# A change to a kernel

A Trainium2 kernel in raw Bass. Each change is traced through the code before it is run; then its result is given, and at the end why.

## The inputs

From the reference program:

~~~python
D_MODEL = 1024
BATCH = 1
SEQ = 512
DEPTH = 1
ATTN_HEADS = 8
HEAD_DIM = 64
ATTN_WIDTH = ATTN_HEADS * HEAD_DIM
MOBA_BLOCK = 256
MOBA_TOPK = 3
MOBA_QCHUNK = 128
REL_BUCKETS = 32
REL_MAX_DISTANCE = 2048
GMLP_WIDTH = D_MODEL // 2
GMLP_GROUPS = 8
GMLP_GROUP_DIM = GMLP_WIDTH // GMLP_GROUPS
GMLP_CHUNK = 128
PEER_HEADS = 8
PEER_NKEYS = 128
PEER_EXPERTS = PEER_NKEYS * PEER_NKEYS
PEER_QDIM = 128
PEER_HALF = PEER_QDIM // 2
PEER_TOPK = 16
PEER_TOKCHUNK = 128
IN_WIDTH = 3 * ATTN_WIDTH + 2 * GMLP_WIDTH + 2 * D_MODEL
NORM_EPS = 1e-6
NEG_INF = -1e30
kernel_name = "hybrid_moba_gmlp_peer_block"
_drawn_inputs = setup_inputs
def setup_inputs(seed: int = 0) -> dict:
    key = jax.random.key(seed)
    ks = jax.random.split(key, 24)
    f32 = jnp.float32
    L = DEPTH
    def nrm(k, shape, scale):
        return jax.random.normal(k, shape, f32) * scale
    return {
        "x": nrm(ks[0], (BATCH, SEQ, D_MODEL), 1.0),
        "c": nrm(ks[1], (BATCH, D_MODEL), 1.0),
        "ada_w": nrm(ks[2], (L, D_MODEL, 6 * D_MODEL), 0.5 * D_MODEL ** -0.5),
        "ada_b": nrm(ks[3], (L, 6 * D_MODEL), 0.02),
        "pre_g1": 1.0 + nrm(ks[4], (L, D_MODEL), 0.02),
        "post_g1": 1.0 + nrm(ks[5], (L, D_MODEL), 0.02),
        "w_in": nrm(ks[6], (L, D_MODEL, IN_WIDTH), D_MODEL ** -0.5),
        "gmlp_ln_g": 1.0 + nrm(ks[7], (L, GMLP_WIDTH), 0.02),
        "gmlp_ln_b": nrm(ks[8], (L, GMLP_WIDTH), 0.02),
        "gmlp_w_s": nrm(ks[9], (L, GMLP_GROUPS, GMLP_CHUNK, GMLP_CHUNK), GMLP_CHUNK ** -0.5),
        "gmlp_b_s": 1.0 + nrm(ks[10], (L, GMLP_GROUPS, GMLP_CHUNK), 0.02),
        "rel_bias": nrm(ks[11], (REL_BUCKETS, ATTN_HEADS), 0.5),
        "w_branch_attn": nrm(ks[12], (L, ATTN_WIDTH, D_MODEL), ATTN_WIDTH ** -0.5),
        "w_branch_gmlp": nrm(ks[13], (L, GMLP_WIDTH, D_MODEL), GMLP_WIDTH ** -0.5),
        "w_out": nrm(ks[14], (L, D_MODEL, D_MODEL), D_MODEL ** -0.5),
        "pre_g2": 1.0 + nrm(ks[15], (L, D_MODEL), 0.02),
        "post_g2": 1.0 + nrm(ks[16], (L, D_MODEL), 0.02),
        "peer_w_query": nrm(ks[17], (L, D_MODEL, PEER_HEADS * PEER_QDIM), D_MODEL ** -0.5),
        "peer_sub_keys": nrm(ks[18], (L, 2, PEER_NKEYS, PEER_HALF), PEER_HALF ** -0.5),
        "peer_u": nrm(ks[19], (L, PEER_EXPERTS, D_MODEL), D_MODEL ** -0.5),
        "peer_v": nrm(ks[20], (L, PEER_EXPERTS, D_MODEL), D_MODEL ** -0.5),
    }
def setup_inputs(seed=0):
    import zlib
    import numpy as np
    out = dict(_drawn_inputs(seed))
    spreads = {}
    factors = {'gmlp_ln_g': 3.466, 'gmlp_ln_b': 3.648, 'gmlp_b_s': 2.87, 'post_g2': 8.0}
    for name, (base, spread) in spreads.items():
        noise = np.random.default_rng([zlib.crc32(name.encode()), seed]).standard_normal(out[name].shape)
        drawn = base * np.exp(spread * noise) if base else spread * noise
        out[name] = jnp.asarray(drawn.astype(out[name].dtype))
    for name, factor in factors.items():
        out[name] = (out[name] * factor).astype(out[name].dtype)
    return out
~~~

## The kernel

This version passes the check below. Parts that the changes do not touch are left out, as marked.

~~~python
from contextlib import ExitStack
import math
import numpy as np
import concourse.bass as bass
from concourse import mybir
P = 128
D = 1024
S = 512
NT = S // P
KD = D // P
HALF = 512
H, DH = 8, 64
AW = H * DH
GW = D // 2
G, GD = 8, 64
BUCKETS, MAX_DIST = 32, 2048
PH, NK, QD = 8, 128, 128
TOPK = 16
EPS = 1e-6
# ... lines 20 to 27 left out
N_ADA, N_IN = 6 * D // HALF, (3 * AW + 2 * GW + 2 * D) // HALF
# ... lines 29 to 32 left out
SLOT = {block: (n + 1) % 2 for n, block in enumerate(BLOCKS[:N_IN])}
SLOT |= {("branch", 0): 0, ("branch", 1): 1, ("out", 0): 2, ("out", 1): 0}
TURN = {block: sum(SLOT[other] == SLOT[block] for other in BLOCKS[:n]) for n, block in enumerate(BLOCKS)}
# ... lines 36 to 38 left out
PAIR_NO = {pair: p for p, pair in enumerate(PAIRS)}
# ... lines 40 to 57 left out
DT = NT - 1
EX = P // 2
DS = DT * P - EX
STEP = 4
N_STEP = NK // STEP
# ... lines 63 to 82 left out
FROM = [sum((i1 - i0) * nj for i0, i1, nj in PIECES[:n]) for n in range(4)]
# ... lines 84 to 87 left out
OWN, SPLIT = NT - 1, NT - 2
# ... lines 89 to 108 left out
def place(jobs, some):
    for n, job in enumerate(jobs):
# ... lines 111 to 147 left out
BESIDE = [("sc", 2, q) for q in range(4)] + [("pq", 3, f) for f in range(2)] \
    + [("sc", 3, q) for q in range(4)] + [("kT", t) for t in range(1, DT)]
# ... lines 150 to 157 left out
NORM_NO = {norm: n + 1 for n, norm in enumerate(NORMS)}
def build(nc, x, c, ada_w, ada_b, rows_g, w_in, ln_gb, w_s, b_s, rel, w_branch, w_out, w_query, keys,
  u_exp, u_by_key, v_exp, hot, ident_in, anti_in, out):
    bias_dram = nc.dram_tensor("bias_scratch", [H, 2 * S], F32, kind="Internal").ap()
    ctx = ExitStack()
    with ctx:
        def sb(name, shape, dt=F32):
            return ctx.enter_context(nc.sbuf_tensor(name, shape, dt))
        def sem(name):
            return ctx.enter_context(nc.semaphore(name))
        base_byte = -(-nc.sbuf_base // 64) * 64
        def at(name, kb, shape, dt=F32):
            t = nc.alloc_sbuf_tensor_at(name, shape, dt, offset=base_byte + int(kb * 1024))
            return t[tuple(slice(None) for _ in shape)]
        xr = at("xr", 0, [P, NT, D])
        gate2 = at("gate2", 16, [P, D])
        sums = at("sums", 20, [P, 2, HALF])
# ... lines 175 to 181 left out
        nat = at("nat", 35.5, [P, NT, D])
        bias = at("bias", 35.5, [P, H, S])
        w_hi = [at(f"w_hi{r}", kb, [P, 2, HALF], F32R) for r, kb in enumerate((51.5, 55.5, 12))]
        mods3 = at("mods3", 59.5, [P, 3, D])
        ring = at("ring", 71.5, [P, RING, KD, HALF])
        ring_lo = at("ring_lo", 71.5, [P, 2, KD, HALF], F32R)
# ... lines 188 to 196 left out
        ada_third = at("ada_third", 143.5, [P, KD, HALF])
        va = at("va", 151.5, [P, NT, S])
        zu = at("zu", 159.5, [P, NT, S])
        junk = at("junk", 159.5, [P, D])
# ... lines 201 to 204 left out
        ga = at("ga", 175.5, [P, NT, D])
        gains = at("gains", 0, [P, 3, D])
        ada_blk = at("ada_blk", 175.5, [P, 2, KD, HALF])
        gg = at("gg", 191.5, [P, NT, D])
        h2_own = at("h2_own", 20, [P, D])
        pqT = at("pqT", 24, [P, PH, P])
        acc0 = at("acc0", 28, [P, D])
        skb = at("skb", 32, [P, 2 * NK])
        junk2 = at("junk2", 87.5, [P, D])
        picks = [at(f"picks{t}", kb, [P, 3, P]) for t, kb in enumerate((99.5, 101, 177, 175.5))]
        h2T = at("h2T", 119.5, [P, KD, S])
        wq = at("wq", 135.5, [P, 2, KD, HALF])
# ... lines 217 to 221 left out
        halves_span = [at(f"halves{n}", kb, [P, kbs * 256]) for n, (kb, kbs) in enumerate(((35.5, 8), (167.5, 24), (135.5, 8)))]
# ... lines 223 to 228 left out
        expd = [at(f"expd{e}", kb, [P, P]) for e, kb in enumerate((91.5, 103, 108.5, 174.5))]
        h2 = [at(f"h2_{t}", kb, [P, D]) for t, kb in enumerate((183.5, 187.5, 183.5))] + [h2_own]
        scores = at("scores", 191.5, [P, 2, PH, 2 * NK])
        early, late = (at(f"lists{e}", kb, [P, 1280]) for e, kb in enumerate((92, 103.5)))
# ... lines 233 to 245 left out
        h2x = at("h2x", 203.5, [P, D])
# ... lines 247 to 249 left out
        first_hot1 = [at(f"first_hot1_{r}", kb, [P, 4, P]) for r, kb in enumerate((109.5, 111.5))]
        first_hot2 = [at(f"first_hot2_{r}", kb, [P, 4, P]) for r, kb in enumerate((113.5, 115.5))]
        apart = at("apart", 117.5, [P, 4, P])
        late_apart = at("late_apart", 28, [P, 4, P])
        hot1 = [at(f"hot1_{r}", kb, [P, 4, P]) for r, kb in enumerate((163.5, 165.5, 167.5, 169.5))]
        hot2 = [at(f"hot2_{r}", kb, [P, 4, P]) for r, kb in enumerate((24, 26, 171.5, 32))]
        lane_i = at("lane_i", 174.5, [P, P], mybir.dt.int32)
        lane = at("lane", 175, [P, P])
        staged = [at("staged0", 35.5, [P, NK, P]), at("staged1", 99.5, [P, NK, P]), at("staged2", 67.5, [P, NK, EX])]
        u_raw = at("u_raw", 35.5, [P, STEP, KD, P])
        v_raw = at("v_raw", 51.5, [P, STEP, D])
        w_row = at("w_row", 131.5, [P, STEP, DS])
        u_hi = at("u_hi", 137.5, [P, 2, KD, P], F32R)
        u_lo = at("u_lo", 145.5, [P, 2, KD, P], F32R)
        v_hi = at("v_hi", 153.5, [P, 2, D], F32R)
        v_lo = at("v_lo", 161.5, [P, 2, D], F32R)
        gel = at("gel", 169.5, [P, 2, DS])
        gated = at("gated", 172.5, [P, 2, DS])
        g_both = at("g_both", 177, [P, 2, DS, 2], F32R)
        u_rows = [at(f"u_rows{s}", 99.5 + 4 * s, [P, D]) for s in range(ROWS)]
        v_rows = [at(f"v_rows{s}", kb, [P, D]) for s, kb in enumerate((0, 4, 8, 12, 123.5, 127.5))]
        x_back = at("x_back", 35.5, [P, NT, D])
        u_early = [at(f"u_early{s}", 4 * s, [P, KD, P]) for s in range(4)]
        a_out = [at(f"a_out{s}", 28 + 1.25 * s, [P, DS]) for s in range(3)]
        a_early = at("a_early", 32.5, [P, DS])
        h2T_kept = at("h2T_kept", 0, [P, KD, DS])
        gel_begun = [at(f"gel_begun{c}", 12 + 1.25 * c, [P, DS]) for c in range(BEGUN)]
        acc_x = at("acc_x", 24, [P, D])
# ... lines 278 to 288 stand in the diff
            return gate2[:, :] if row == 5 else mods3[:, row - 2, :]
        def cols(a, n=1):
            return small[:, a:a + n]
        sumsq, ms, rstd = (lambda k, t: cols(4 * k + t)), (lambda k, t: cols(16 + 4 * k + t)), \
            (lambda k, t: cols(32 + 4 * k + t))
        mhalf = cols(48)
        one = cols(49)
        four_picks = small[:, 216:224].rearrange("p (a j) -> p a j", a=2)
        bs = cols(52, G)
        bn, mv = (lambda t: cols(60 + 6 * t, 6)), (lambda t: cols(84 + 2 * t, 2))
        v_ms, v_rstd = (lambda t: cols(92 + t)), (lambda t: cols(96 + t))
        mx, nmx, rsum, rinv = (lambda h, i: cols(100 + 4 * (h % 4) + i)), (lambda h, i: cols(116 + 4 * (h % 4) + i)), \
            (lambda h, i: cols(132 + 4 * (h % 4) + i)), (lambda h, i: cols(148 + 4 * (h % 4) + i))
        ccol, ecol, scol = cols(164, KD), cols(172, KD), cols(180, KD)
        rel_sb = small[0:BUCKETS + 1, 188:188 + H]
        shift_col, scale_col = small[:, 216:224], small[:, 224:232]
        ada_b_col, gain1_col = small[:, 232:248], small[:, 248:256]
        def prob(h, i):
            at = [0, 128, 384, 768][i]
            return probs[:, h % 2, at:at + P * (i + 1)]
        banks = [ctx.enter_context(nc.psum_tensor(f"bank{i}", [P, HALF], F32)) for i in range(8)]
        bank_full = [sem(f"bank_full{i}") for i in range(8)]
        bank_free = [sem(f"bank_free{i}") for i in range(8)]
# ... lines 312 to 328 left out
        x_in = [sem(f"x_in{t}") for t in range(NT)]
        c_in, col_in, gains_in, ident_landed, ln_in, ws_in, bs_in = (
            sem(n) for n in ("c_in", "col_in", "gains_in", "ident_landed", "ln_in", "ws_in", "bs_in"))
        ada_b2_in = sem("ada_b2_in")
        ada_in = [[sem(f"ada_in{r}_{half}") for half in range(2)] for r in range(3)]
        hot_in, rel_in, rel_mask, bias_out, bias_in, keys_in = (
            sem(n) for n in ("hot_in", "rel_in", "rel_mask", "bias_out", "bias_in", "keys_in"))
        blk_in = [[sem(f"blk_in{r}_{half}") for half in range(2)] for r in range(RING)]
        w_hi_done, w_lo_done, pairs_used, h_scaled, h_hi_done, h_lo_done, xn_ready = (
            sem(n) for n in ("w_hi_done", "w_lo_done", "pairs_used", "h_scaled", "h_hi_done", "h_lo_done", "xn_ready"))
        ya_copied, ya_hi_done, ya_lo_done, yg_copied, yg_hi_done, yg_lo_done = (
            sem(n) for n in ("ya_copied", "ya_hi_done", "ya_lo_done", "yg_copied", "yg_hi_done", "yg_lo_done"))
        cond_exp, cond_ready, sq_ready, rstd_ready, pool_const, pool_chain, dve_chain = (
            sem(n) for n in ("cond_exp", "cond_ready", "sq_ready", "rstd_ready", "pool_const", "pool_chain",
                             "dve_chain"))
        v_var, v_rs, v_normed, ws_masked, yg_ready, max_ready, exp_ready, p_ready = (
            sem(n) for n in ("v_var", "v_rs", "v_normed", "ws_masked", "yg_ready", "max_ready",
                             "exp_ready", "p_ready"))
        merged, x_new, h2_ready, idx_ready = (sem(n) for n in ("merged", "x_new", "h2_ready", "idx_ready"))
        wq_in, expd_ready, h2_hi_done, h2_lo_done, picks_ready, hot1_act, hot2_pool, hots_dve, apart_done = (
            sem(n) for n in ("wq_in", "expd_ready", "h2_hi_done", "h2_lo_done", "picks_ready", "hot1_act",
                             "hot2_pool", "hots_dve", "apart_done"))
        w_full, w_staged, picks_copied = sem("w_full"), sem("w_staged"), sem("picks_copied")
        picked, merge_read, own_gelu_done = (
            sem(n) for n in ("picked", "merge_read", "own_gelu_done"))
        w_stored = [sem(f"w_stored{i}") for i in range(2)]
        w_upper_stored = sem("w_upper_stored")
        x_saved, x_returned = sem("x_saved"), sem("x_returned")
        u_raw_in, v_raw_in, w_row_in = ([sem(f"{n}{q}") for q in range(STEP)]
                                        for n in ("u_raw_in", "v_raw_in", "w_row_in"))
        u_hi_done, u_lo_done, v_hi_done, v_lo_done, a_full, gel_done, gated_done, g_hi_done, g_lo_done, v_done = (
            sem(n) for n in ("u_hi_done", "u_lo_done", "v_hi_done", "v_lo_done", "a_full", "gel_done",
                             "gated_done", "g_hi_done", "g_lo_done", "v_done"))
        y_full, y_squared, y_normed = sem("y_full"), sem("y_squared"), sem("y_normed")
        h2x_in, ex_ready, ex_in, ex_placed = (sem(n) for n in ("h2x_in", "ex_ready", "ex_in", "ex_placed"))
        fold_ready, parts_copied, folded = sem("fold_ready"), sem("parts_copied"), sem("folded")
        idx_u_set, idx_v_set, u_rows_in, v_rows_in, u_rows_used, v_rows_used = (
            [sem(f"{n}{part}") for part in range(ROWS // PART)]
            for n in ("idx_u_set", "idx_v_set", "u_rows_in", "v_rows_in", "u_rows_used", "v_rows_used"))
        coef_tick, acc_tick = sem("coef_tick"), sem("acc_tick")
# ... lines 369 to 375 stand in the diff
        DS_GROUPS = P // 4
        ALL_GROUPS = DS // 4
        v_rows_by = v_exp.rearrange("(i b) d -> b i d", b=NK)
        class Blocks:
            def __init__(self, array, axis):
                self.array, self.axis = array, axis
            def __getitem__(self, b):
                at_b = slice(b, b + 1) if isinstance(b, int) else bass.ds(b, 1)
                if self.axis == 0:
                    return self.array[at_b].rearrange("o p n -> (o p) n")
                if self.axis == 2:
                    return self.array[:, :, at_b].rearrange("p t o n -> p (t o) n")
                return self.array[:, at_b].rearrange("p o n -> p (o n)")
        a_dram = nc.dram_tensor("a_scratch", [N_RUN, P, DS], F32, kind="Internal").ap()
        u_blocks, v_blocks, w_rows, a_blocks = Blocks(u_by_key, 0), Blocks(v_rows_by, 0), Blocks(w_dram, 2), Blocks(a_dram, 0)
        def early_landed(k):
            return x_in[k % 4], 32 + 16 * (k // 4 + 1)
        def pair_done(eng, p):
            jobs, _, last = jobs_of(p)
            if last:
                multiplied(eng, jobs[-1])
            else:
                eng.wait_ge(pairs_used, sum(not jobs_of(r)[2] for r in range(p + 1)))
# ... lines 399 to 406 left out
        def ada_landed(eng, b, half):
            r, turn_of = ada_place(ADA_ORDER.index(b))
            eng.wait_ge(ada_in[r][half], 16 * (turn_of + 1))
            return ada_rows(ADA_ORDER.index(b))
        sources = {"ada": ada_w, "in": w_in, "branch": w_branch, "out": w_out}
        def w_src(kind, b):
            return sources[kind][:, b * HALF:(b + 1) * HALF].rearrange("(k p) n -> p k n", p=P)
        block = ctx.enter_context(nc.Block())
        @block.sync
        def _(sp):
            sp.dma_start(ccol, c).then_inc(c_in, 16)
            sp.dma_start(ident[:, :], ident_in).then_inc(ident_landed, 16)
            sp.dma_start(col_src[0:16, :], ada_b[0:2 * D].rearrange("(r p) -> r p", p=P)).then_inc(col_in, 16)
            sp.dma_start(col_src[16:24, :], rows_g[0:D].rearrange("(r p) -> r p", p=P)).then_inc(col_in, 16)
# ... lines 421 to 423 left out
            def load(block, half):
# ... lines 425 to 429 left out
                rows = slice(4 * half, 4 * half + 4)
                sp.dma_start(ring[:, SLOT[block], rows], w_src(*block)[:, rows]).then_inc(blk_in[SLOT[block]][half], 16)
            def load_ada(b):
                n = ADA_ORDER.index(b)
# ... lines 434 to 436 left out
                for half in range(2):
                    rows = slice(4 * half, 4 * half + 4)
# ... lines 439 to 450 left out
            sp.dma_start(mods3[:, :, :].rearrange("p a d -> p (a d)"),
                         ada_b[2 * D:5 * D].partition_broadcast(P)).then_inc(ada_b2_in, 16)
            sp.dma_start(gate2, ada_b[5 * D:6 * D].partition_broadcast(P)).then_inc(ada_b2_in, 16)
# ... lines 454 to 456 left out
            sp.dma_start(gains[:, :, :].rearrange("p a d -> p (a d)"),
                         rows_g[D:4 * D].partition_broadcast(P)).then_inc(gains_in, 16)
# ... lines 459 to 470 left out
            for b in range(2):
                sp.dma_start(wq[:, b], w_query[:, b * HALF:(b + 1) * HALF].rearrange("(k p) n -> p k n", p=P))\
# ... lines 473 to 511 left out
            for half in range(2):
                rows, cut = slice(half * EX, (half + 1) * EX), slice(half * EX, (half + 1) * EX)
# ... lines 514 to 524 left out
            sp.wait_ge(w_stored[1], 16)
            for q in range(STEP):
                load_gates(q, q)
            def refill(n, c):
                b, q = n * RUN + c, c % STEP
                sp.wait_ge(v_lo_done, b + 1)
                sp.wait_ge(gated_done, b + 1)
                if is_ahead(c + STEP):
                    sp.dma_start(a_early, a_blocks[n + (c + STEP) // RUN]).then_inc(a_early_in, 16)
                else:
                    load_units(q, b + STEP)
                load_values(q, b + STEP)
                load_gates(q, b + STEP)
            sp.wait_ge(a_saved, 16 * N_RUN)
            with sp.Fori(0, N_RUN - 1) as n:
                for place in range(RUN):
                    refill(n, place)
            for place in range(RUN - STEP):
                refill(N_RUN - 1, place)
# ... lines 544 to 555 stand in the diff
        def _(pool):
            chain = [0]
            def link(ins):
                chain[0] += 1
                ins.then_inc(pool_chain, 1)
                pool.wait_ge(pool_chain, chain[0])
            def norm(k, t):
                pool.wait_ge(sq_ready, NORM_NO[k, t])
                link(pool.tensor_scalar(ms(k, t), sumsq(k, t), 1.0 / D, EPS, ALU.mult, ALU.add))
                pool.tensor_tensor(rstd(k, t), ms(k, t), mhalf, ALU.pow).then_inc(rstd_ready, 1)
            pool.memset(rel_sb, NEG).then_inc(rel_mask, 1)
            link(pool.memset(mhalf, -0.5))
            for t in range(NT):
                norm(0, t)
            stored(pool, ("ext", 0), ("ext", 1))
            pool.dma_start(bias_dram, ext).then_inc(bias_out, 16)
            pool.wait_ge(bias_out, 16)
            multiplied(pool, *group("xT"))
            pool.wait_ge(chunks_summed, 6)
            pool.dma_start(bias, bass.AP(bias_dram.tensor, 0, [[1, P], [2 * S, H], [1, S]])).then_inc(bias_in, 16)
# ... lines 576 to 580 left out
            for t in range(NT):
                pool.wait_ge(v_var, t + 1)
                link(pool.tensor_scalar(v_ms(t), mv(t)[:, 1:2], 1.0, EPS, ALU.mult, ALU.add))
                pool.tensor_tensor(v_rstd(t), v_ms(t), mhalf, ALU.pow).then_inc(v_rs, 1)
# ... lines 585 to 589 left out
            link(pool.iota(lane_i, pattern=[[1, P]], base=0, channel_multiplier=0))
# ... lines 591 to 593 left out
            def gather(n, part, table, rows, ix, ix_set, landed):
                slots = slice(part * PART, (part + 1) * PART)
                at_n = slice(n, n + 1) if isinstance(n, int) else bass.ds(n, 1)
# ... lines 597 to 607 left out
            def gate_rows(n, g, to, token, some):
# ... lines 609 to 622 left out
                for j in some:
                    ins = pool.tensor_scalar(to[:, j], lane, four[:, 0, j:j + 1], four[:, 1, j:j + 1],
                                             ALU.is_equal, ALU.mult)
# ... lines 626 to 640 left out
            multiplied(pool, *group("h2T"))
            pool.wait_ge(idx_ready, 1)
            pool.wait_ge(w_stored[1], 16)
            for part in range(2):
                gather_u(0, part)
            pool.wait_ge(x_saved, 16 * NT)
            pool.wait_ge(a_early_full, N_RUN)
            pool.wait_ge(a_full, BEGUN)
            gather_v(0, 0)
            pool.wait_ge(gated_done, BEGUN)
            gather_v(0, 1)
            def next_rows(n):
                for part in range(2):
                    pool.wait_ge(u_rows_used[part], n + 1)
                    pool.nop().then_inc(pool_passed, 1)
                    gather_u(n + 1, part)
                for part in range(2):
                    pool.wait_ge(v_rows_used[part], n + 1)
                    pool.nop().then_inc(pool_passed, 1)
# ... lines 660 to 673 stand in the diff
            def start(*job):
                if PLACES[job][1]:
                    pe.wait_ge(free(*job), PLACES[job][1])
                return bank(*job)
            def full(last, *job):
                last.then_inc(bank_full[PLACES[job][0]], 1)
            def product(job, pairs):
                o = start(*job)
                for k, (a, b) in enumerate(pairs):
                    last = pe.matmul(o[:, :], a, b, start=(k == 0), stop=(k == len(pairs) - 1))
                full(last, *job)
            def transposes(job, blocks):
                o = start(*job)
                for k, a in enumerate(blocks):
                    last = pe.transpose(o[:, k * P:(k + 1) * P], a, ident[:, :])
                full(last, *job)
            pe.wait_ge(hot_in, 16)
            pe.wait_ge(rel_in, 16)
            for f in range(2):
                o = start("ext", f)
                full(pe.matmul(o[0:H, :], rel_sb, hot_sb[:, f * HALF:(f + 1) * HALF], start=True, stop=True),
# ... lines 695 to 703 left out
            def columns(b):
                n = ADA_ORDER.index(b)
# ... lines 706 to 711 left out
            def pair(p, some=range(4)):
# ... lines 713 to 725 left out
                for j, job in enumerate(jobs):
                    if j not in some:
                        continue
                    o = start(*job) if first else bank(*job)
                    cut = slice(j * P, (j + 1) * P)
                    for c in range(2):
# ... lines 732 to 736 left out
                        for n, (a, b) in enumerate(terms):
# ... lines 738 to 743 left out
            def logits(m, some):
                for i in some:
                    w = P * (i + 1)
                    o = [start("s", 2 * m + e, i) for e in range(2)]
                    for e in range(2):
                        rows = slice(DH * e, DH * e + DH)
# ... lines 750 to 761 left out
            for p in range(4, 22):
                pair(p)
                b = ada_behind(p)
                if b is not None:
                    n = ADA_ORDER.index(b)
# ... lines 767 to 789 left out
            def values(m):
                stored(pe, *[("pT", 2 * m + e, i) for e in range(2) for i in range(NT)])
                o = [start("pv", 2 * m + e) for e in range(2)]
                for j in range(NT):
                    for e in range(2):
                        h, rows = 2 * m + e, slice(DH * e, DH * e + DH)
# ... lines 796 to 971 left out
            def second(n, c):
# ... lines 973 to 977 left out
                for f in range(2):
                    o, half = banks[2 * (DT - 1) + f][:, :], slice(f * HALF, (f + 1) * HALF)
                    pe.matmul(o, both, v_hi[:, r, half], start=is_first, stop=False)
                    last = pe.matmul(o, both, v_lo[:, r, half], start=False, stop=is_last)
                if is_last:
                    last.then_inc(y_full, 1)
                for t in range(DT - 1):
                    hi, lo = (g_both[:, r, t * P:(t + 1) * P, a] for a in range(2))
                    for f in range(2):
                        o, half = banks[2 * t + f][:, :], slice(f * HALF, (f + 1) * HALF)
# ... lines 988 to 990 left out
                    if is_last:
                        last.then_inc(y_full, 1)
# ... lines 993 to 1011 left out
            pe.wait_ge(v_rows_used[1], N_STEP)
            for f in range(2):
                half = slice(f * HALF, (f + 1) * HALF)
                pe.matmul(banks[6 + f][EX:P, :], fold[:, 1], acc_x[:, half], start=True, stop=True)
                pe.wait_ge(parts_copied, f + 1)
                pe.matmul(banks[6 + f][0:EX, :], fold[:, 0], y_parts[:, half], start=True, stop=True).then_inc(folded, 1)
        @block.scalar
        def _(act):
# ... lines 1020 to 1023 left out
            def squares(k, t, a, spare):
                if NT * k + t:
                    act.wait_ge(sq_ready, NT * k + t)
                act.activation(spare, a, ACT.Square, accum_out=sumsq(k, t)).then_inc(sq_ready, 1)
# ... lines 1028 to 1032 left out
            for f in range(2):
                o = take(act, "ext", f)
                act.activation(ext[:, f * HALF:(f + 1) * HALF], o[0:H, :], ACT.Copy).then_inc(free("ext", f), 1)
# ... lines 1036 to 1078 left out
            def gates(b):
                gate, f = (ga, b - 5) if b < 7 else (gg, b - 7)
                for j in range(4):
                    o = take(act, "in", b, j)
                    act.activation(gate[:, j, f * HALF:(f + 1) * HALF], o[:, :], ACT.Tanh, scale=0.5)\
                        .then_inc(free("in", b, j), 1)
            def soft(m, some=range(NT)):
                for i in some:
                    for h in (2 * m, 2 * m + 1):
                        act.wait_ge(max_ready, in_order(h, i))
                        act.activation(prob(h, i), prob(h, i), ACT.Exp, bias=nmx(h, i), accum_out=rsum(h, i))\
# ... lines 1090 to 1110 left out
            for m in range(H // 2):
# ... lines 1112 to 1122 left out
                for h in (2 * m, 2 * m + 1):
                    rows = slice(DH * (h % 2), DH * (h % 2) + DH)
# ... lines 1125 to 1134 left out
                if m < 2:
                    half = slice(2 * m, 2 * m + 2)
# ... lines 1137 to 1147 left out
            def mixer_half(t, f):
                o = take(act, "y", t, f)
                act.activation(nat[:, t, f * HALF:(f + 1) * HALF], o[:, :], ACT.Copy).then_inc(free("y", t, f), 1)
# ... lines 1151 to 1155 left out
            def squares_of(k, t, a, spare):
                act.wait_ge(sq_ready, sq[0])
                act.activation(spare, a, ACT.Square, accum_out=sumsq(k, t)).then_inc(sq_ready, 1)
# ... lines 1159 to 1224 left out
            def stage(g, r, t, at_token):
                act.wait_ge(w_full, g + 1)
                o = banks[6 + r][:, :].rearrange("p (t b) -> p b t", t=4)
                tokens = slice(at_token, at_token + 4) if isinstance(at_token, int) else bass.ds(at_token, 4)
# ... lines 1229 to 1243 left out
            def first_hots(g):
# ... lines 1245 to 1249 left out
                for j in range(4):
                    at_t = slice(4 * g + j, 4 * g + j + 1)
# ... lines 1252 to 1321 left out
            def half_gates(n, c):
                j, q = n * RUN + c, c % STEP
                at_j = slice(j, j + 1) if isinstance(j, int) else bass.ds(j, 1)
# ... lines 1325 to 1341 left out
                act.activation(g_both[:, r, :, 0], gated[:, r], ACT.Copy).then_inc(g_hi_done, 1)
                if not isinstance(b, int) or b + 1 < NK:
                    half_gates(n, c + 1)
                    v_high(n, c + 1)
            def own_gelu(n):
                act.wait_ge(u_rows_used[1], n + 1)
                act.activation(dots_gelu, dots, ACT.Gelu_apprx_tanh).then_inc(own_gelu_done, 1)
            v_high(0, 0)
            act.wait_ge(w_staged, ALL_GROUPS)
            half_gates(0, 0)
            for c in range(1, BEGUN):
                gelu_begun(c)
            def run(n):
                for c in range(RUN):
                    block_step(n, c)
                    first_rows = isinstance(n, int) and n == 0 and c < STEP
                    if c % STEP == (2 if first_rows else 1):
                        own_gelu(n * (RUN // STEP) + c // STEP)
            run(0)
# ... lines 1361 to 1382 stand in the diff
            def link(ins):
                chain[0] += 1
                ins.then_inc(dve_chain, 1)
                dve.wait_ge(dve_chain, chain[0])
            dve.wait_ge(cond_exp, 1)
            link(dve.tensor_scalar(scol, ecol, 1.0, None, ALU.add))
            link(dve.reciprocal(scol, scol))
            link(dve.tensor_tensor(scol, scol, ccol, ALU.mult))
            dve.memset(ones, 1.0).then_inc(cond_ready, 1)
            o = take(dve, "colT")
            dve.tensor_copy(ada_b_col[:, 0:KD], o[:, 0:KD])
            dve.tensor_scalar(ada_b_col[:, KD:2 * KD], o[:, KD:2 * KD], 1.0, None, ALU.add)
            dve.tensor_copy(gain1_col, o[:, 2 * KD:3 * KD]).then_inc(free("colT"), 1)
            stored(dve, ("colT",))
            def plus_bias(b):
                o = take(dve, "ada", b)
                half = mod(b // 2)[:, (b % 2) * HALF:(b % 2 + 1) * HALF]
                dve.tensor_tensor(half, o[:, :], half, ALU.add).then_inc(free("ada", b), 1)
            def with_gain(row):
                n, one, by = {2: (0, 0.0, ALU.add), 4: (1, 1.0, ALU.add), 5: (2, math.sqrt(D), ALU.mult)}[row]
                stored(dve, ("ada", 2 * row), ("ada", 2 * row + 1))
                dve.wait_ge(gains_in, 16)
                dve.scalar_tensor_tensor(mod(row), mod(row), one, gains[:, n], by, ALU.mult).then_inc(mods_ready, 1)
            def chunks(b):
                n = ADA_ORDER.index(b)
# ... lines 1408 to 1412 left out
                ins = dve.tensor_scalar(s, w[:, 0, :], scol[:, 0:1], None, ALU.mult)
                for k in range(1, KD):
                    link(ins)
                    if k == 4:
                        ada_landed(dve, b, 1)
                    ins = dve.scalar_tensor_tensor(s, w[:, k, :], scol[:, k:k + 1], s, ALU.mult, ALU.add)
                ins.then_inc(chunks_summed, 1)
            def column(b):
                o = take(dve, "col", b)
                at_b = slice(4 * (b % 2), 4 * (b % 2) + 4)
                if b < 2:
                    link(dve.tensor_tensor(shift_col[:, at_b], o[:, 0:4], ada_b_col[:, 0:KD][:, at_b], ALU.add))
                else:
                    link(dve.tensor_tensor(scale_col[:, at_b], o[:, 0:4], ada_b_col[:, KD:2 * KD][:, at_b], ALU.add))
                    link(dve.tensor_tensor(scale_col[:, at_b], scale_col[:, at_b], gain1_col[:, at_b], ALU.mult))
                dve.nop().then_inc(free("col", b), 1)
            def rows_scaled(q):
                for k in (2 * q, 2 * q + 1):
                    ins = dve.tensor_scalar(xnT[:, k], xnT[:, k], scale_col[:, k:k + 1], shift_col[:, k:k + 1],
                                            ALU.mult, ALU.add)
                ins.then_inc(h_scaled, 1)
            def rows_low(q):
                dve.wait_ge(h_hi_done, q + 1)
                dve.wait_ge(h_scaled, q + 1)
                two = slice(2 * q, 2 * q + 2)
                dve.tensor_tensor(hT_lo[:, two], xnT[:, two], hT_hi[:, two].bitcast(F32), ALU.subtract)\
                    .then_inc(h_lo_done, 1)
            def low(p):
                block, q = PAIRS[p]
                two = slice(2 * q, 2 * q + 2)
# ... lines 1443 to 1445 left out
            def zv_spread(t):
                stored(dve, ("in", 4, t))
                link(dve.bn_stats(bn(t), zv[:, t, :]))
                dve.bn_aggr(mv(t), bn(t)).then_inc(v_var, 1)
            def zv_normed(t):
                dve.wait_ge(v_rs, t + 1)
                link(dve.tensor_scalar(zv[:, t, :], zv[:, t, :], mv(t)[:, 0:1], v_rstd(t), ALU.subtract, ALU.mult))
                link(dve.tensor_tensor(zv[:, t, :], zv[:, t, :], ln_row[:, 0, :], ALU.mult))
                dve.tensor_tensor(zv[:, t, :], zv[:, t, :], ln_row[:, 1, :], ALU.add).then_inc(v_normed, 1)
# ... lines 1455 to 1501 left out
            for q in range(4):
                o = take(dve, "mix", q)
                for e in range(2):
                    g = 2 * q + e
                    u = zu[:, :, g * GD:(g + 1) * GD]
                    ins = dve.scalar_tensor_tensor(u, o[:, e * 256:(e + 1) * 256].rearrange("p (n c) -> p n c", n=NT),
                                                   bs[:, g:g + 1], u, ALU.add, ALU.mult)
# ... lines 1509 to 1511 left out
            def biased(m, some=range(NT)):
                if m and 0 in some:
                    multiplied(dve, *[("pT", 2 * m - 2 + e, i) for e in range(2) for i in range(NT)])
                for i, h in [(i, 2 * m + e) for i in some for e in range(2)]:
                    o = take(dve, "s", h, i)
                    w = P * (i + 1)
                    link(dve.tensor_tensor_reduce(out=prob(h, i), in0=o[:, 0:w], in1=bias[:, h, w - 1::-1], scale=1.0,
                                                  scalar=LOWEST, op0=ALU.add, op1=ALU.max, accum_out=mx(h, i)))
                    dve.nop().then_inc(free("s", h, i), 1)
                    dve.tensor_scalar(nmx(h, i), mx(h, i), -1.0, None, ALU.mult).then_inc(max_ready, 1)
            def normed(h):
                for i in range(NT):
                    dve.wait_ge(exp_ready, in_order(h, i))
                    link(dve.reciprocal(rinv(h, i), rsum(h, i)))
                    dve.tensor_scalar(prob(h, i), prob(h, i), rinv(h, i), None, ALU.mult).then_inc(p_ready, 1)
# ... lines 1527 to 1534 left out
            for m in range(H // 2):
# ... lines 1536 to 1547 left out
                if m < 2:
                    half = slice(2 * m, 2 * m + 2)
# ... lines 1550 to 1553 left out
            def attention_gated(f):
                cut = slice(f * HALF, (f + 1) * HALF)
                for t in range(NT):
                    o = take(dve, "ba", t, f)
                    dve.scalar_tensor_tensor(ga[:, t, cut], ga[:, t, cut], 1.0, o[:, :], ALU.add, ALU.mult)\
                        .then_inc(free("ba", t, f), 1)
            def merge(f):
                cut = slice(f * HALF, (f + 1) * HALF)
                for t in range(NT):
                    o = take(dve, "bg", t, f)
                    dve.scalar_tensor_tensor(gg[:, t, cut], gg[:, t, cut], 1.0, o[:, :], ALU.add, ALU.mult)\
                        .then_inc(free("bg", t, f), 1)
                    stored(dve, ("ba", t, f), ("bg", t, f))
                    dve.tensor_tensor(ga[:, t, cut], ga[:, t, cut], gg[:, t, cut], ALU.add).then_inc(merged, 1)
# ... lines 1568 to 1578 left out
            def x_step(t):
                dve.wait_ge(rstd_ready, NORM_NO[1, t])
                dve.wait_ge(x_in[t], 32)
                link(dve.scalar_tensor_tensor(nat[:, t, :], nat[:, t, :], rstd(1, t), mod(2), ALU.mult, ALU.mult))
                dve.tensor_tensor(xr[:, t, :], xr[:, t, :], nat[:, t, :], ALU.add).then_inc(x_new, 1)
            def h2_step(t):
                rows = h2[t]
                dve.wait_ge(rstd_ready, NORM_NO[2, t])
                link(dve.scalar_tensor_tensor(rows, xr[:, t, :], rstd(2, t), mod(4), ALU.mult, ALU.mult))
                dve.tensor_tensor(rows, rows, mod(3), ALU.add).then_inc(h2_ready, 1)
# ... lines 1589 to 1594 left out
            def pick(t):
# ... lines 1596 to 1620 left out
                for lo, hi, (i0, i1, nj) in zip(FROM, FROM[1:], PIECES):
                    shape = [P, PH, i1 - i0, nj]
                    by_side = top.rearrange("p (h a) k -> p h a k", a=2)
                    ins = dve.tensor_tensor(
                        cands[:, :, lo:hi].rearrange("p h (i j) -> p h i j", j=nj),
                        by_side[:, :, 0, i0:i1].unsqueeze(3).to_broadcast(shape),
                        by_side[:, :, 1, 0:nj].unsqueeze(2).to_broadcast(shape), ALU.add)
# ... lines 1628 to 1665 left out
                tick(dve.scalar_tensor_tensor(i_of, place[:, 2], -float(PAST), place[:, 1], ALU.add, ALU.max))
                settled()
                tick(dve.scalar_tensor_tensor(i_of, place[:, 0], float(8 - FROM[2]), i_of, ALU.add, ALU.max))
                settled()
                tick(dve.tensor_scalar(first, i_of, 4.0, float(4 * PAST), ALU.mult, ALU.add))
                settled()
                tick(dve.scalar_tensor_tensor(first, i_of, float(FROM[2] - 8), first, ALU.add, ALU.min))
                settled()
                tick(dve.scalar_tensor_tensor(first, i_of, float(TOPK), first, ALU.mult, ALU.min))
# ... lines 1675 to 1681 left out
                for half in range(2):
                    sides = slice(PH * half, PH * half + PH)
# ... lines 1684 to 1694 left out
                for half in range(2):
                    rows = slice(4 * TOPK * half, 4 * TOPK * half + 4 * TOPK)
# ... lines 1697 to 1700 left out
            def divide(t):
                dve.wait_ge(expd_ready, t + 1)
                heads = expd[t].rearrange("p (h k) -> p h k", h=PH)
                tick(dve.tensor_reduce(esum, heads, AX, ALU.add))
# ... lines 1705 to 1707 left out
                dve.tensor_tensor(picks[t][:, 2, :].rearrange("p (h k) -> p h k", h=PH), heads,
                                  einv.unsqueeze(2).to_broadcast([P, PH, TOPK]), ALU.mult).then_inc(picks_ready, 1)
# ... lines 1710 to 1722 left out
            tick(dve.scalar_tensor_tensor(starts.bitcast(U32), picks[SPLIT][:, 0, :], float(NK), picks[SPLIT][:, 1, :],
                                          ALU.mult, ALU.add))
            settled()
            dve.nop().then_inc(ex_ready, 1)
            by_four = [picks[OWN][:, a].rearrange("p (n s) -> p n s", s=GRP) for a in range(3)]
            mine = (slice(0, 3, 2), slice(0, 2)), (slice(4, 6), slice(2, 4))
            for to, of in mine:
                ins = dve.scalar_tensor_tensor(idx_by[:, :, to], by_four[0][:, :, of], float(NK), by_four[1][:, :, of],
                                               ALU.mult, ALU.add)
# ... lines 1732 to 1742 left out
            def four_groups(m):
                for r in range(4):
# ... lines 1745 to 1749 left out
                    for j in range(4 - POOL_ROWS[r]):
                        token = bass.ds(m * 16 + (4 * r + j), 1)
                        ins = dve.tensor_scalar(hot2[r][:, j], lane, picksT[:, 1, token], picksT[:, 2, token],
                                                ALU.is_equal, ALU.mult)
# ... lines 1754 to 1770 left out
            link(dve.memset(acc0, 0.0))
# ... lines 1772 to 1781 left out
            def block_step(n, c):
# ... lines 1783 to 1785 left out
                dve.tensor_tensor(gated[:, r], gel_begun[c] if begun_early(n, c) else gel[:, r], w_row[:, q], ALU.mult)\
# ... lines 1787 to 1796 left out
            def own(n, q):
# ... lines 1798 to 1800 left out
                if q < 2:
                    dve.wait_ge(u_rows_in[part], n * rows_in + rows_in)
                    for s in slots:
                        ins = dve.scalar_tensor_tensor(u_rows[s], u_rows[s], 1.0, h2x if s in EXTRA else h2_own,
                                                       ALU.mult, ALU.mult, accum_out=dots[:, s:s + 1])
# ... lines 1806 to 1808 left out
                if q == 2:
                    dve.wait_ge(own_gelu_done, n + 1)
                    if after_first:
                        dve.wait_ge(v_rows_used[1], n)
                    at_n = slice(n, n + 1) if isinstance(n, int) else bass.ds(n, 1)
                    dve.tensor_tensor(coef, dots_gelu, gate_by[:, at_n].rearrange("p o s -> p (o s)"), ALU.mult)\
# ... lines 1815 to 1817 left out
                for s in slots:
                    into = acc_x if s in EXTRA else acc0
# ... lines 1820 to 1827 left out
                    elif s == 4:
                        dve.wait_ge(v_rows_used[0], n + 1)
                    elif s == 5:
                        dve.wait_ge(acc_tick, n * 4 + 4)
                    ins = dve.scalar_tensor_tensor(into, v_rows[s], coef[:, s:s + 1], into, ALU.mult, ALU.add)
                    ins.then_inc(v_rows_used[part] if s % PART == PART - 1 else acc_tick, 1)
# ... lines 1834 to 1841 left out
                    own(n * (RUN // STEP) + c // STEP, c % STEP)
                    next_values(n, c)
            block_step(0, 0)
            next_values(0, 0)
            block_step(0, 1)
            own(0, 0)
            next_values(0, 1)
            block_step(0, 2)
            own(0, 1)
            next_values(0, 2)
            block_step(0, 3)
            own(0, 2)
            own(0, 3)
            next_values(0, 3)
            two = ident.rearrange("p (t a) -> p t a", a=2)
            dve.tensor_tensor(fold[:, 0], two[:, :, 0], two[:, :, 1], ALU.add)
            dve.tensor_tensor(fold[:, 1], ident[:, 0:EX], ident[:, EX:P], ALU.add).then_inc(fold_ready, 1)
            blocks(0, range(STEP, RUN))
            with dve.Fori(1, N_RUN - 1) as n:
# ... lines 1861 to 1880 stand in the diff
    from concourse.bass_utils import run_bass_kernel_spmd
    a = np.asarray
    half = QD // 2
    keys = np.zeros((QD, 2 * NK), np.float32)
    for side in range(2):
        keys[side * half:(side + 1) * half, side * NK:(side + 1) * NK] = a(peer_sub_keys)[0, side].T
    arrays = {
        "x": a(x), "c": a(c)[0].reshape(KD, P).T, "ada_w": a(ada_w)[0], "ada_b": a(ada_b)[0],
        "rows_g": np.concatenate([a(pre_g1)[0], a(post_g1)[0], a(pre_g2)[0], a(post_g2)[0]]),
        "w_in": a(w_in)[0], "ln_gb": np.stack([a(gmlp_ln_g)[0], a(gmlp_ln_b)[0]]),
        "w_s": a(gmlp_w_s)[0].transpose(2, 0, 1), "b_s": a(gmlp_b_s)[0].T, "rel": a(rel_bias),
        "w_branch": np.concatenate([a(w_branch_attn)[0], a(w_branch_gmlp)[0]]), "w_out": a(w_out)[0],
        "w_query": a(peer_w_query)[0], "keys": keys, "u_exp": a(peer_u)[0],
        "u_by_key": a(peer_u)[0].reshape(NK, NK, KD, P).transpose(1, 3, 2, 0).reshape(NK, P, KD * NK),
        "v_exp": a(peer_v)[0],
        "hot": bucket_onehot(), "ident_in": np.eye(P, dtype=np.float32),
        "anti_in": np.eye(P, dtype=np.float32)[::-1],
    }
    arrays = {k: np.ascontiguousarray(v) for k, v in arrays.items()}
    nc = bacc.Bacc("TRN2", target_bir_lowering=False, num_devices=1)
    args = [nc.dram_tensor(k, list(v.shape), F32, kind="ExternalInput").ap() for k, v in arrays.items()]
    out = nc.dram_tensor("out", [1, S, D], F32, kind="ExternalOutput").ap()
    build(nc, *args, out)
    return run_bass_kernel_spmd(nc, [arrays], core_ids=[0]).results[0]["out"]
~~~

## The check

Each version is built for the chip and then run in the instruction-level simulator with its race detector on. The run must end, and the outputs must be finite and agree with the reference within bounds. A version can fail by a data race, a semaphore race, a deadlock, NaN or inf, wrong values, a read of memory that it has not written, or a refusal by the build. The simulator fills memory that was never written with NaN and refuses most reads of bytes that still belong to an earlier tile.

## Change 1, to the kernel above

~~~diff
--- before.py
+++ after.py
@@ -278,11 +278,16 @@
         fold = at("fold", 32, [P, 2, EX])
         y_out = at("y_out", 99.5, [P, DT, D])
         y_parts = at("y_parts", 111.5, [P, D])
-        junk3 = at("junk3", 115.5, [P, D])
+        y_own = at("y_own", 119.5, [P, D])
+        own_junk = at("own_junk", 67.5, [P, D])
+        y_junk = at("y_junk", 71.5, [P, DT, D])
         tiny = small[:, 224:256]
         idx_u, idx_v = tiny[:, 0:ROWS].bitcast(U32), tiny[:, ROWS:2 * ROWS].bitcast(U32)
         dots, dots_gelu, coef = (tiny[:, n * ROWS:(n + 1) * ROWS] for n in (2, 3, 4))
         y_sq, y_rstd = tiny[:, 0:7], tiny[:, 7:11]
+        ENDS = [0, OWN, 1, 2]
+        def squared(t):
+            return sum(1 if e == OWN else 2 for e in ENDS[:ENDS.index(t) + 1])
         def y_bank(t, f):
             return (banks[2 * t + f] if t < DT - 1 else banks[6 + f])[:, :]
         def mod(row):
@@ -369,7 +374,7 @@
         a_early_full, a_copied, a_saved, a_early_in = (
             sem(n) for n in ("a_early_full", "a_copied", "a_saved", "a_early_in"))
         chunks_summed, mods_ready = sem("chunks_summed"), sem("mods_ready")
-        out_ready, out_stored = sem("out_ready"), sem("out_stored")
+        out_ready, out_stored, y_scaled = sem("out_ready"), sem("out_stored"), sem("y_scaled")
         dve_tick, pool_passed, scores_read = sem("dve_tick"), sem("pool_passed"), sem("scores_read")
         w_dram = nc.dram_tensor("w_scratch", [P, SPLIT, NK, P], F32, kind="Internal").ap()
         x_dram = nc.dram_tensor("x_scratch", [S, D], F32, kind="Internal").ap()
@@ -544,12 +549,14 @@
             sp.wait_ge(u_lo_done, split(N_RUN, 0))
             for t in range(NT):
                 sp.dma_start(x_back[:, t, :], x_dram[t * P:(t + 1) * P, :]).then_inc(x_returned, 16)
-            sp.wait_ge(out_ready, 1)
-            sp.dma_start(out[0, OWN * P:(OWN + 1) * P, :], acc0).then_inc(out_stored, 16)
-            for t in range(DT):
+            for t in ENDS:
+                if t == OWN:
+                    sp.wait_ge(out_ready, squared(OWN))
+                    sp.dma_start(out[0, OWN * P:(OWN + 1) * P, :], y_own).then_inc(out_stored, 16)
+                    continue
                 for f in range(2):
                     half = slice(f * HALF, (f + 1) * HALF)
-                    sp.wait_ge(out_ready, 2 * t + f + 2)
+                    sp.wait_ge(out_ready, squared(t) + f - 1)
                     sp.dma_start(out[0, t * P:(t + 1) * P, half], y_out[:, t, half]).then_inc(out_stored, 16)
             sp.wait_ge(out_stored, 16 * (2 * DT + 1))
         @block.gpsimd
@@ -660,14 +667,14 @@
                     gather_v(n + 1, part)
             with pool.Fori(0, N_STEP - 1) as n:
                 next_rows(n)
-            pool.wait_ge(y_squared, 1)
-            link(pool.tensor_scalar(y_sq[:, 2 * DT:2 * DT + 1], y_sq[:, 2 * DT:2 * DT + 1], 1.0, D * EPS,
-                                    ALU.mult, ALU.add))
-            pool.tensor_tensor(y_rstd[:, DT:DT + 1], y_sq[:, 2 * DT:2 * DT + 1], mhalf, ALU.pow).then_inc(y_normed, 1)
-            for t in range(DT):
-                pool.wait_ge(y_squared, 2 * t + 3)
-                a, b = (y_sq[:, 2 * t + f:2 * t + f + 1] for f in range(2))
-                link(pool.tensor_scalar(a, a, b, D * EPS, ALU.add, ALU.add))
+            for t in ENDS:
+                pool.wait_ge(y_squared, squared(t))
+                if t == OWN:
+                    a = y_sq[:, 2 * DT:2 * DT + 1]
+                    link(pool.tensor_scalar(a, a, 1.0, D * EPS, ALU.mult, ALU.add))
+                else:
+                    a, b = (y_sq[:, 2 * t + f:2 * t + f + 1] for f in range(2))
+                    link(pool.tensor_scalar(a, a, b, D * EPS, ALU.add, ALU.add))
                 pool.tensor_tensor(y_rstd[:, t:t + 1], a, mhalf, ALU.pow).then_inc(y_normed, 1)
         @block.tensor
         def _(pe):
@@ -1361,22 +1368,27 @@
             with act.Fori(1, N_RUN - 1) as n:
                 run(n)
             run(N_RUN - 1)
-            act.wait_ge(v_rows_used[1], N_STEP)
             act.wait_ge(sq_ready, sq[0])
-            act.activation(junk3, acc0, ACT.Square, accum_out=y_sq[:, 2 * DT:2 * DT + 1]).then_inc(y_squared, 1)
+            def squares_at_end(t):
+                if t == OWN:
+                    act.wait_ge(v_rows_used[1], N_STEP)
+                    act.activation(own_junk, acc0, ACT.Square, accum_out=y_sq[:, 2 * DT:2 * DT + 1]).then_inc(y_squared, 1)
+                    return
+                for f in range(2):
+                    if t == DT - 1:
+                        act.wait_ge(folded, f + 1)
+                    act.activation(y_junk[:, t, f * HALF:(f + 1) * HALF], y_bank(t, f), ACT.Square,
+                                   accum_out=y_sq[:, 2 * t + f:2 * t + f + 1]).then_inc(y_squared, 1)
             act.wait_ge(y_full, 1)
             for f in range(2):
                 act.activation(y_parts[:, f * HALF:(f + 1) * HALF], banks[2 * (DT - 1) + f][:, :], ACT.Copy)\
                     .then_inc(parts_copied, 1)
-            for t in range(DT):
-                if t < DT - 1:
-                    act.wait_ge(y_full, t + 2)
-                for f in range(2):
-                    if t == DT - 1:
-                        act.wait_ge(folded, f + 1)
-                    act.wait_ge(y_squared, 2 * t + f + 1)
-                    act.activation(junk3[:, 0:HALF], y_bank(t, f), ACT.Square,
-                                   accum_out=y_sq[:, 2 * t + f:2 * t + f + 1]).then_inc(y_squared, 1)
+            act.wait_ge(y_full, 2)
+            squares_at_end(0)
+            squares_at_end(OWN)
+            act.wait_ge(y_full, 3)
+            squares_at_end(1)
+            squares_at_end(2)
         @block.vector
         def _(dve):
             chain = [0]
@@ -1861,20 +1873,27 @@
                 blocks(n, range(RUN))
             blocks(N_RUN - 1, range(RUN))
             dve.wait_ge(v_rows_used[1], N_STEP)
-            dve.wait_ge(y_normed, 1)
+            dve.tensor_tensor(y_own, acc0, gate2, ALU.mult).then_inc(y_scaled, 1)
+            for t in range(DT):
+                for f in range(2):
+                    if t < DT - 1:
+                        dve.wait_ge(y_full, t + 2)
+                    else:
+                        dve.wait_ge(folded, f + 1)
+                    half = slice(f * HALF, (f + 1) * HALF)
+                    dve.tensor_tensor(y_out[:, t, half], y_bank(t, f), gate2[:, half], ALU.mult).then_inc(y_scaled, 1)
             dve.wait_ge(x_returned, 16 * NT)
-            r = y_rstd[:, DT:DT + 1]
-            link(dve.scalar_tensor_tensor(acc0, acc0, r, gate2, ALU.mult, ALU.mult))
-            dve.tensor_tensor(acc0, x_back[:, OWN, :], acc0, ALU.add).then_inc(out_ready, 1)
-            for t in range(DT):
+            dve.wait_ge(y_scaled, 2 * DT + 1)
+            for n, t in enumerate(ENDS):
+                dve.wait_ge(y_normed, n + 1)
                 r = y_rstd[:, t:t + 1]
-                dve.wait_ge(y_normed, t + 2)
+                if t == OWN:
+                    dve.scalar_tensor_tensor(y_own, y_own, r, x_back[:, OWN, :], ALU.mult, ALU.add).then_inc(out_ready, 1)
+                    continue
                 for f in range(2):
                     half = slice(f * HALF, (f + 1) * HALF)
-                    link(dve.scalar_tensor_tensor(y_out[:, t, half], y_bank(t, f), r, gate2[:, half],
-                                                  ALU.mult, ALU.mult))
-                    dve.tensor_tensor(y_out[:, t, half], x_back[:, t, half], y_out[:, t, half], ALU.add)\
-                        .then_inc(out_ready, 1)
+                    dve.scalar_tensor_tensor(y_out[:, t, half], y_out[:, t, half], r, x_back[:, t, half],
+                                             ALU.mult, ALU.add).then_inc(out_ready, 1)
 def kernel(x, c, ada_w, ada_b, pre_g1, post_g1, w_in, gmlp_ln_g, gmlp_ln_b, gmlp_w_s, gmlp_b_s, rel_bias,
            w_branch_attn, w_branch_gmlp, w_out, pre_g2, post_g2, peer_w_query, peer_sub_keys, peer_u, peer_v):
     import concourse.bacc as bacc
~~~

### Trace

1. The diff, hunk by hunk.
- Hunk 1: drops `junk3`; adds `y_own` (119.5 KiB, `[P, D]`), `own_junk` (67.5), `y_junk` (71.5, `[P, DT, D]`), `ENDS`, `squared(t)`.
- Hunk 2: adds semaphore `y_scaled`.
- Hunk 3 (sync): stores follow `ENDS`, wait on `out_ready` through `squared`, the own tile is stored from `y_own`.
- Hunk 4 (pool): norms follow `ENDS`, wait on `y_squared` through `squared`; touch `y_sq`, `y_rstd`, `y_normed`.
- Hunk 5 (scalar): `parts_copied` copies now come first; squares in order 0, OWN, 1, 2 into `own_junk` and `y_junk`; the `y_squared` self-waits go; the `v_rows_used[1]` wait moves.
- Hunk 6 (vector): new products `y_bank(t, f) * gate2` and `acc0 * gate2` before any `y_normed` wait; then one fused instruction per piece.

2. Constants and counts. NT = 4, DT = 3, OWN = 3, `ENDS = [0, 3, 1, 2]`. `squared` gives 0→2, 3→3, 1→5, 2→7. ScalarE increments `y_squared` twice for tile 0 (2), once for OWN (3), twice for 1 (5), twice for 2 (7). Pool's waits 2, 3, 5, 7 match. Pool increments `y_normed` in `ENDS` order, and VectorE waits `n + 1` in the same order. VectorE raises `out_ready` to 1, 2 (tile 0), 3 (OWN), 4, 5, 6, 7. Sync waits `squared(t) + f - 1`: 1, 2; then 3; then 4, 5; then 6, 7. Seven stores give `out_stored` 112 = 16 × 7. `y_scaled` gets 1 + 6 = 7 increments and is awaited at `2 * DT + 1` = 7. Every count agrees.

3. Indices and values. `y_rstd` is `tiny[:, 7:11]`, four columns; t = OWN writes column 3, the old `DT` column. Before: (y × r × gate2) + x. After: (y × gate2) × r + x. The same product up to rounding. `y_own` is written by `dve.tensor_tensor(y_own, acc0, gate2, ALU.mult)` before its read, separated by `dve.wait_ge(y_scaled, 2 * DT + 1)`. Each new instruction has at most one PSUM input, and SBUF operands start at partition 0. Legal operands.

4. Banks. `y_bank(0, f)` is banks 0 and 1, `y_bank(1, f)` banks 2 and 3, `y_bank(2, f)` banks 6 and 7. In `second`, the last block increments `y_full` first for banks 4 and 5 (1), then for t = 0 (2), then t = 1 (3). `folded` reaches 1 after bank 6 is complete, 2 after bank 7. TensorE against readers: both engines wait `y_full >= t + 2` or `folded >= f + 1` before reading, so no read meets a matmul write in these banks.

5. ScalarE against VectorE on banks 0 to 3. Before the change VectorE read `y_bank(t, f)` only after `dve.wait_ge(y_normed, t + 2)`, which followed pool's wait on `y_squared`, which followed ScalarE's squares of both halves. That chain ordered the two readers. Is it kept?
- VectorE now: `dve.wait_ge(y_full, t + 2)`, then `dve.tensor_tensor(y_out[:, t, half], y_bank(t, f), gate2[:, half], ...)`. For t = 0, f = 0 it reads bank 0 after `v_rows_used[1] >= N_STEP` and `y_full >= 2`.
- ScalarE now: `act.wait_ge(y_full, 2)`, `squares_at_end(0)`, reading bank 0 then bank 1.
- ScalarE has no wait on `y_scaled`; the only wait on it is VectorE's own. VectorE's first `y_normed` wait comes after all six bank reads, and it never waits on `y_squared`.
- `v_rows_used[1]` is raised by VectorE itself, so it carries nothing from ScalarE's tail. ScalarE waits on it only in `squares_at_end(OWN)`, after the reads of banks 0 and 1, and it is raised before VectorE's bank reads, so it orders neither way.
Both engines are released by the same increment of `y_full` and read all 128 partitions of bank 0. The same holds for bank 1, and for banks 2 and 3 at `y_full >= 3`. The Trainium skill, "PSUM — Partial Sum Buffer", states that two different engines on one bank and quadrant at once raise a collision error, a ScalarE read with a VectorE read included, and that colliding readers mostly get wrong data. The suspicion stands: an unordered pair on one PSUM bank.

6. Banks 6 and 7. ScalarE: `act.wait_ge(folded, f + 1)` then Square of `y_bank(2, f)`. VectorE: `dve.wait_ge(folded, f + 1)` then the product from the same bank. One increment releases both again, with nothing between them. So all six banks carry the conflict of step 5.

7. The moved wait `act.wait_ge(v_rows_used[1], N_STEP)`. The `y_parts` copies at 111.5 to 115.5 KiB now precede it. `u_rows[s]` lies at 99.5 + 4s, so `u_rows[3]` covers 111.5 to 115.5. VectorE's last use of the `u_rows` is in `own` with q < 2. ScalarE's last `own_gelu(31)` waits `u_rows_used[1] >= 32` inside `run(N_RUN - 1)`, before the copies. The lines that increment `u_rows_used` are left out. With part 1 raised after the dots over its slots, the copy is ordered. The accumulator outputs into `y_sq` (`tiny[:, 0:7]`) overlap `idx_u` and the start of `idx_v` (ROWS is left out; `v_rows` lists six addresses, which puts `idx_v` at 6 to 12). `squares_at_end(0)` writes columns 0 and 1, within `idx_u`, whose last gather landed before the last dots. Column 6 is written by the OWN square, behind the moved wait. Pool writes `y_rstd` column 0 (`tiny` 7, inside `idx_v`) after only `y_squared >= 2`, which no longer implies `v_rows_used[1] >= 32`; the last `gather_v` is issued earlier on pool, and its index handling is in lines left out. This stays an open possibility of the same kind.

8. New addresses. `y_own` spans 119.5 to 123.5: with six rows this is `u_rows[5]`, finished before VectorE's wait on `v_rows_used[1]`; `v_rows[4]` starts at 123.5, clear of it. `own_junk` 67.5 to 71.5 and `y_junk` 71.5 to 83.5 lie over `staged2` (67.5 to 99.5) and `junk2` does not overlap (87.5). `staged2` is not stored to DRAM: `w_dram` has only `SPLIT` = 2 tiles, for `staged0` and `staged1`; the lines that read `staged2` are left out, and its last read likely comes before the squares. Each square now has its own junk slice, which is what makes the removed `y_squared` self-waits unnecessary.

9. `acc0`. ScalarE squares it and VectorE multiplies it into `y_own`; both only read SBUF after `v_rows_used[1] >= 32`, and the in-place write is gone. `y_out` (99.5 to 111.5) over `u_rows[0..2]` is written after the same wait.

10. Deadlock? TensorE's fold needs `v_rows_used[1]` and `parts_copied`, both available without the tail. VectorE waits `folded` before `y_normed`; ScalarE's squares wait on nothing from VectorE's tail; pool follows ScalarE. No cycle forms.

11. Weighing. Counts, values and liveness hold. The fault present in the printed lines on every schedule is the missing order between ScalarE's squares and VectorE's new products on banks 0 to 3, 6 and 7, first at bank 0 once `y_full` reaches 2. The open point in step 7 ranks below it and would be of the same class. The forecast is a data race in the form of a PSUM bank conflict; a pass would need the check to accept two unordered readers of a bank.

Verdict before the run: it fails with a data race (chance of passing: 17 in 100).

### Result

The version failed with a data race.

~~~text
PsumBankConflict: PSUM bank conflict (core 0): DVE READ(bank0) and the earlier Activation READ(bank0) both use PSUM bank 0, partitions 0-31, and nothing orders them: the earlier instruction is Activation instruction #1194 and engine DVE is only synchronized with Activation instructions through #1191.
Prior Instruction I-8063 : ACT Activation wait:S[y_full]>=2 out=[dt.float32@y_junk_185_set:[[3072, 128], [1, 512]], dt.float32@small_57_set+224:[[256, 128], [1, 1]]] in=[dt.float32@bank0_set:[[512, 128], [1, 512]], 0, 1, 0] func=ActivationFunctionType.Square  update:S[y_squared]++1
Current Instruction I-11065 : DVE TensorTensor wait:S[y_full]>=2 out=[dt.float32@y_out_181_set:[[3072, 128], [1, 512]]] in=[dt.float32@bank0_set:[[512, 128], [1, 512]], dt.float32@gate2_50_set:[[1024, 128], [1, 512]]] op=AluOpType.mult  update:S[y_scaled]++1
~~~

## Trying a fix

Step 5 found it: ACT I-8063, the Square of bank0, and DVE I-11065, its product with `gate2`, both wait `y_full` >= 2; DVE is synchronized only through #1191, not #1194. Step 6 adds banks 6 and 7. Every product needs its half's `y_squared` count.

~~~diff
--- before.py
+++ after.py
@@ -1881,4 +1881,5 @@
                     else:
                         dve.wait_ge(folded, f + 1)
+                    dve.wait_ge(y_squared, squared(t) + f - 1)
                     half = slice(f * HALF, (f + 1) * HALF)
                     dve.tensor_tensor(y_out[:, t, half], y_bank(t, f), gate2[:, half], ALU.mult).then_inc(y_scaled, 1)
~~~

The added waits are 1, 2, 4, 5, 6, 7, exactly the increments raised by the squares of banks 0, 1, 2, 3, 6, 7, so each product follows its square. ScalarE needs nothing from VectorE after `v_rows_used[1]`, so no cycle forms. The remaining risk is a hidden overlap: `y_rstd` column 0 over `idx_v`, or `own_junk` over `staged2`. With six rows, that `idx_v` column is likely in part 0, consumed before the last block, so a pass is likely. Chance of passing: 87 in 100.

The patched version passed the check.

The run confirms that the six added waits leave no race or deadlock that the check finds; the patched version was not run on a chip. The patch cures the fault. It keeps the `y_full` and `folded` waits, which the `y_squared` counts already imply, so they add no order. It gives up the overlap of a half's product with its own square; the products still precede the `y_normed` waits. The forecast's six rows and part 0 rest on left-out lines.

## Why change 1 failed

The rule comes from the Trainium skill, "PSUM — Partial Sum Buffer": two different engines must not use one bank and 32-partition quadrant at once, even when both only read. In the original kernel `dve.wait_ge(y_normed, t + 2)`, behind pool's wait on `y_squared`, kept VectorE's reads behind ScalarE's squares.

A run on a chip would be harmed whenever the two reads overlap in time: that page reports a collision error and mostly wrong data for the readers.

The trace in hindsight. Step 5 decided it: both readers of bank 0 stand behind `y_full >= 2`. The conflicts on banks 1, 2, 3 (step 5) and 6, 7 (step 6) are not reported, since the run stopped at bank 0; the patch orders them too. Step 7 rested on left-out lines (the `u_rows_used` increments, the value of ROWS, the index handling in `gather`), and step 8 on the unprinted reads of `staged2`. The patched version keeps the pool write of `y_rstd` column 0 behind `y_squared >= 2`, the early `y_parts` copies and the new addresses, and the simulator accepts them.

To carry over. When a read or write of a PSUM bank is moved ahead of a wait, check whether that wait also kept it apart from another engine's read or write in the same bank and 32-partition quadrant. Two engines that each wait only on the matmul's semaphore are not ordered against each other.
